# Adaptive-norm block with spatial gating, state-space branch and output projection

A Trainium2 kernel in Tile, and a series of changes to it. Each change is traced through the code, then its result is given.

The kernel normalises `x`, transposes and modulates it into `hfs` tiles, and multiplies it by column blocks of `w_in` with float32r operands split into a high and a low part; block sums (`t1` to `t4`) serve a seven-product matrix scheme. The first phase is a software pipeline: `first_products(n)` yields 12 times per step, and `prepare` and `sums` attach the next step's transposes, `matvec`, `modulation` and block sums to numbered points. PSUM pool `ps0` uses eight banks: two for `px`, one for `pm`, one for `pd`, and four for the two `accw` tiles. `pin` keeps the matmuls, transposes and loads in program order, and the framework adds semaphores and slot waits from the traced accesses. Later phases run weight pairs through `later`/`run_tasks` slots, then the state-space groups, the projections and the final normalisation.

## The inputs

The reference program's inputs, by name, type and shape:

~~~text
x: float32 [1, 1024, 1024]
c: float32 [1, 1024]
ada_w: float32 [1, 1024, 3072]
ada_b: float32 [1, 3072]
norm_w: float32 [1, 1024]
w_in: float32 [1, 1024, 11296]
gm_ln_w: float32 [1, 1024]
gm_ln_b: float32 [1, 1024]
gm_ws: float32 [1, 8, 128, 128]
gm_bs: float32 [1, 8, 128]
conv_w: float32 [1, 4, 4096]
conv_b: float32 [1, 4096]
dt_bias: float32 [1, 32]
a_log: float32 [1, 32]
d_skip: float32 [1, 32]
ssm_norm_w: float32 [1, 2048]
w_proj_a: float32 [1, 1024, 1024]
w_proj_b: float32 [1, 2048, 1024]
w_out: float32 [1, 1024, 1024]
final_norm_w: float32 [1024]
~~~

## The kernel

This version passes the check below. Parts that the changes do not touch are left out, as marked.

~~~python
from contextlib import ExitStack
import concourse.bass as bass
import concourse.tile as tile
from concourse import mybir
from concourse._compat import with_exitstack
from concourse.masks import make_identity
F32 = mybir.dt.float32
F32R = mybir.dt.float32r
I32 = mybir.dt.int32
AF = mybir.ActivationFunctionType
ALU = mybir.AluOpType
PSUM = bass.MemoryType.PSUM
DRAM = bass.MemoryType.DRAM
P = 128
D = 1024
S = 1024
KT = D // P
NCH = S // P
NG = 8
HPG = 4
NH = 32
HD = 64
EPS = 1e-6
COL_U, COL_V, COL_ZG = 0, 1024, 2048
COL_Z = 3072
COL_XBC = 5120
COL_DT = 9216
COL_GA, COL_GB = 9248, 10272
# ... lines 29 to 35 left out
):
    nc = tc.nc
    V, A, G, PE = nc.vector, nc.scalar, nc.gpsimd, nc.tensor
# ... lines 39 to 42 left out
    dram = ctx.enter_context(tc.tile_pool(name="dram", bufs=1, space=DRAM))
    def dt_(shape, name):
        return dram.tile(shape, F32, name=name, tag=name)
# ... lines 46 to 54 left out
    wb_d = [dram.tile([P, 5, 2, 512], F32, name=f"wb_d{k}", tag=f"wb_d{k}") for k in range(KT)]
    s_d = [dt_([P, 4, 6, 256], f"s_d{g}") for g in range(NG)]
    const = ctx.enter_context(tc.tile_pool(name="const", bufs=1))
    def cst(shape, name, dt=F32):
        return const.tile(shape, dt, name=name, tag=name)
    edge = ctx.enter_context(tc.tile_pool(name="edge", bufs=1, side="right"))
    def edg(shape, name):
        return edge.tile(shape, F32, name=name, tag=name)
    pin = tc.keep_in_program_order
    def mm(acc, l, r, first=True, last=True):
        pin(PE.matmul(acc, l, r, start=first, stop=last))
    def tp(dst, src, idn):
        pin(PE.transpose(dst, src, idn))
    def f32(t):
        return t.bitcast(F32)
    def load(dst, src):
        pin(nc.sync.dma_start(dst, src))
    def store(dst, src):
        nc.scalar.dma_start(dst, src)
# ... lines 74 to 100 left out
    cd = cst([P, NCH * NH], "cd")
    ssq = cst([P, NG * NCH + 24], "ssq")
    conv_wt = cwt.rearrange("p (k i) -> p k i", k=4)
    conv_bt = par2[:, 0:32]
# ... lines 105 to 107 left out
    hpool = tc.tile_pool(name="hpool", bufs=1, reuse_waits="tile")
    hp = hpool.__enter__()
    BN = ("b11", "t1", "t2", "b22", "t3", "b21", "t4")
    bop = {}
    for nm in BN:
        bop[nm] = [[hp.tile([P, 512], F32R, name=f"{nm}{v}{k}", tag=f"{nm}{v}{k}") for k in range(4)] for v in "hl"]
    KS = (0, 4, 1, 5, 2, 6, 3, 7)
    W0 = 256
    NB0 = 2
    ps0 = tc.tile_pool(name="ps0", bufs=1, space=PSUM)
    psum0 = ps0.__enter__()
    def ax(name, tag="pm"):
        return psum0.tile([P, 512], F32, name=name, tag=tag, bufs=2 if tag == "px" else 1)
    hfs = {}
    def last_split(nm):
        hi, lo, t = bop[nm][0][3], bop[nm][1][3], hfs[{"t1": (3, 0), "t2": (7, 1), "t3": (3, 1), "t4": (7, 0)}[nm]]
        pin(A.copy(hi, t))
        pin(V.tensor_sub(lo, t, f32(hi)))
    w4pool = tc.tile_pool(name="w4pool", bufs=1, side="right", reuse_waits="tile")
    w4p = w4pool.__enter__()
    w4 = [w4p, 6]
    def wide(name, dt=F32):
        return w4[0].tile([P, S], dt, name=name, tag="w4", bufs=w4[1])
    with tc.tile_pool(name="p0", bufs=1, reuse_waits="tile") as p0:
        pxs = {(0, 0): ax("px0_0", "px")}
        pp = ax("pp")
        pd = ax("pd", "pd")
        accw = [psum0.tile([P, 1024], F32, name=f"acc{i}", tag=f"acc{i}") for i in range(NB0)]
        accs = [[t[:, 0:512], t[:, 512:1024]] for t in accw]
        xt = [p0.tile([P, D], F32, name=f"x{t}", tag=f"x{t}") for t in range(NCH)]
        aw, wk = {}, {}
        pms, mds, hhs = {}, {}, {}
        def aw_tile(n):
            return p0.tile([P, KT, 2, P], F32, name=f"aw{n}", tag="aw", bufs=2)
        hf2 = {}
        def hf_tile(k, h):
            if k not in hf2:
                hf2[k] = wide(f"hf{k}")
            return hf2[k][:, h * 512 : (h + 1) * 512]
        aw[0] = aw_tile(0)
        hfs[0, 0] = hf_tile(0, 0)
        pk = p0.tile([P, P], F32, name="pk", tag="pk")
        V.memset(pk, 0.0)
        scz = p0.tile([P, KT, 32], F32, name="scz", tag="scz")
        V.memset(scz, 0.0)
        pkb = p0.tile([P, 2, P], F32, name="pkb", tag="pkb")
        V.memset(pkb[:, 0], 0.0)
        at = 0
        for src, n in [(c, 8), (norm_w, 8), (ada_b, 24)]:
            load(pk[at : at + n, :], src[0].rearrange("(r q) -> r q", q=P))
            at += n
        def load_aw(n):
            k = KS[n]
# ... lines 161 to 165 left out
        def load_w0(n):
            k = KS[n]
            raw = p0.tile([P, W0], F32, name=f"w0r{n}", tag="w0r", bufs=2)
            hi = p0.tile([P, W0], F32R, name=f"w0h{n}", tag="w0h", bufs=2)
            lo = p0.tile([P, W0], F32R, name=f"w0l{n}", tag="w0l", bufs=2)
            load(raw, w_in[k * P : (k + 1) * P, COL_GA : COL_GA + W0])
            wk[n] = (raw, hi, lo)
        def split_w0(n):
            raw, hi, lo = wk[n]
            pin(A.copy(hi, raw))
            pin(V.tensor_sub(lo, raw, f32(hi)))
        def load_x(ts):
            for t in ts:
                load(xt[t], x[t * P : (t + 1) * P, :])
        load_x(range(4))
        load_aw(0)
        load_w0(0)
        load_x(range(4, NCH))
        load_aw(1)
        load_w0(1)
        wd = p0.tile([P, KT, NH], F32, name="wd", tag="wd")
        def late_loads():
            load(wd, w_in[:, COL_DT : COL_DT + NH].rearrange("(k p) c -> p k c", p=P))
            at = 0
            for src, n in [(conv_b, 32), (ssm_norm_w, 16), (gm_ln_w, 8), (gm_ln_b, 8)]:
                load(pkb[at : at + n, 0], src[0].rearrange("(r q) -> r q", q=P))
                at += n
            load(pkb[:, 1], conv_w[0].rearrange("k (i q) -> (k i) q", q=P))
        def warm(n):
            for _ in range(n):
                mm(pd[:, 0:P], ident, ones)
        tp(pp[:, 0:P], pk, ident)
        pin(V.tensor_copy(par, pp[:, 0:P]))
        warm(36)
        pin(V.tensor_scalar_add(par[:, 24:32], par[:, 24:32], 1.0))
        pin(A.activation(sc, par[:, 0:8], AF.Tanh, scale=0.5))
        pin(V.scalar_tensor_tensor(sc, sc, 1.0, par[:, 0:8], op0=ALU.add, op1=ALU.mult))
        pin(V.tensor_scalar_mul(sc, sc, 0.5))
        pin(V.tensor_copy(scz[:, :, 0:1], sc.unsqueeze(2)))
        def matvec(n):
            pms[n] = pm = ax(f"pm{n}")
            for i in range(KT):
                q = i % 4
                mm(pm[32 * q : 32 * q + 32, 0:256], scz[:, i, :], aw[n][:, i].rearrange("p j c -> p (j c)"),
                   i < 4, i >= 4)
            row = p0.tile([P, 256], F32, name=f"row{n}", tag="row", bufs=2)
            pin(A.copy(row, pm[:, 0:256]))
            mds[n] = row
        def modulation(n):
            k, pm, row = KS[n], pms[n], mds[n]
            for j in range(2):
                mm(pm[:, 256 + j : 257 + j], row[:, j * P : (j + 1) * P], ones[:, 0:1])
            md = p0.tile([P, 2], F32, name=f"md{n}", tag="md", bufs=3)
            pin(V.tensor_add(md[:, 0:1], pm[:, 256:257], par[:, 16 + k : 17 + k]))
            pin(V.scalar_tensor_tensor(md[:, 1:2], pm[:, 257:258], par[:, 24 + k : 25 + k], par[:, 8 + k : 9 + k],
                                       op0=ALU.add, op1=ALU.mult))
            mds[n] = md
        def transposes(n, h):
            k = KS[n]
            px = pxs[n, h] if n + h == 0 else ax(f"px{n}_{h}", "px")
            for i in range(4):
                tp(px[:, i * P : (i + 1) * P], xt[4 * h + i][:, k * P : (k + 1) * P], ident)
            pxs[n, h] = px
        def rows_of_h(n, h):
            k, md, px = KS[n], mds[n], pxs[n, h]
            if k < 4 and h:
                b12 = wide(f"b12_{k}", F32R)
                hh, hl = b12[:, 0:512], b12[:, 512:1024]
            else:
                nm = ("b11" if k < 4 else ("b21", "b22")[h])
                hh, hl = bop[nm][0][k % 4], bop[nm][1][k % 4]
            if n + h:
                hfs[k, h] = hf_tile(k, h)
            hf = hfs[k, h]
            if n + h:
                for t in (hh, hf):
                    pin(A.activation(t, px, AF.Identity, scale=md[:, 1:2], bias=md[:, 0:1]))
            else:
                pin(V.tensor_scalar(hf, px, md[:, 1:2], md[:, 0:1], op0=ALU.mult, op1=ALU.add))
                pin(V.tensor_copy(hh, hf))
            pin(V.tensor_sub(hl, hf, f32(hh)))
            hhs[n, h] = (hh, hl)
        def t_split(nm, k, t):
            hi, lo = bop[nm][0][k], bop[nm][1][k]
            A.copy(hi, t)
            V.tensor_sub(lo, t, f32(hi))
        def t_first(k):
            b11, b12 = hfs[k, 0], hfs[k, 1]
            V.tensor_sub(b11, b12, b11)
            t_split("t1", k, b11)
        def t_second(k):
            b11, b12, b22 = hfs[k, 0], hfs[k, 1], hfs[k + 4, 1]
            V.tensor_sub(b12, b22, b12)
            V.tensor_sub(b22, b22, b11)
        def t_third(k):
            b21, b22 = hfs[k + 4, 0], hfs[k + 4, 1]
            V.tensor_sub(b21, b21, b22)
            t_split("t2", k, b22)
        def t_parts(k):
            t_split("t3", k, hfs[k, 1])
            t_split("t4", k, hfs[k + 4, 0])
        def last_sums(step):
            b11, b12, b21, b22 = hfs[3, 0], hfs[3, 1], hfs.get((7, 0)), hfs.get((7, 1))
            if step == 0:
# ... lines 270 to 276 left out
        def first_products(n):
            raw, wh, wl = wk[n]
            for h in halves(n):
                hh, hl = hhs[n, h]
                for lw, r in ((wh, hh), (wl, hh), (wh, hl)):
                    for i, c0 in enumerate((0, P)):
                        mm(accs[i][h], lw[:, c0 : c0 + P], r, n == 0 and lw is wh and r is hh,
                           n == KT - 1 and r is hl)
                        yield
        def dt_products(k):
            for q, (kk, h) in enumerate(((k, 0), (k + 4, 0), (k, 1), (k + 4, 1))):
                mm(pd[32 * q : 32 * q + 32, :], wd[:, kk, :], hfs[kk, h], k == 0, k == 3)
        def halves(n):
            return (0, 1) if KS[n] < 4 or n == 1 else (1, 0)
        sq0 = p0.tile([P, NCH], F32, name="sq0", tag="sq0")
        rs = p0.tile([P, NCH], F32, name="rs", tag="rs")
        junk = p0.tile([P, D], F32, name="junk", tag="junk")
        def square(t):
            pin(A.activation(junk, xt[t], AF.Square, accum_out=sq0[:, t : t + 1]))
        def factors(a, b):
            bs = slice(a, b)
            pin(V.tensor_scalar(sq0[:, bs], sq0[:, bs], 1.0 / D, EPS, op0=ALU.mult, op1=ALU.add))
            pin(G.tensor_tensor(rs[:, bs], sq0[:, bs], nhalf[:, bs], op=ALU.pow))
        def normed(t, half, eng):
            part = xt[t][:, half * 512 : (half + 1) * 512]
            if eng is A:
                pin(A.mul(part, part, rs[:, t : t + 1]))
            else:
                pin(V.tensor_scalar_mul(part, part, rs[:, t : t + 1]))
        def squares(a, b):
            for t in range(a, b):
                square(t)
            factors(a, b)
        squares(0, 3)
        squares(3, 4)
        for half in range(2):
            for t in range(4):
                normed(t, half, V)
        transposes(0, 0)
        split_w0(0)
        matvec(0)
        load_aw(2)
        load_w0(2)
        late_loads()
        transposes(1, 0)
        warm(2)
        modulation(0)
        rows_of_h(0, 0)
        squares(4, 7)
        for t in (4, 5):
            normed(t, 0, V)
        squares(7, 8)
        for t in (6, 7):
            normed(t, 0, V)
        warm(8)
        start = first_products(0)
        for _ in range(6):
            next(start)
        warm(6)
        matvec(1)
        for t in (4, 5):
            normed(t, 1, V)
        transposes(0, 1)
        modulation(1)
        rows_of_h(0, 1)
        split_w0(1)
        for t in (6, 7):
            normed(t, 1, V)
        for _ in range(4):
            next(start)
        rows_of_h(1, 0)
        for _ in start:
            pass
        def prepare(n):
            a, b = halves(n)
            if n == 2:
                return {
                    4: lambda: (transposes(1, 1), rows_of_h(1, 1), matvec(n)),
                    8: lambda: (transposes(n, a), modulation(n), transposes(n, b), rows_of_h(n, a), rows_of_h(n, b)),
                }
            return {
                2: lambda: (matvec(n), transposes(n, a)),
                7: lambda: (modulation(n), transposes(n, b), rows_of_h(n, a), rows_of_h(n, b)),
            }
        def small_parameters():
            pp = ax("pp1")
            for i in range(2):
                tp(pp[:, i * P : (i + 1) * P], pkb[:, i], ident)
            for i in range(2):
                pin(V.tensor_copy((par2, cwt)[i], pp[:, i * P : (i + 1) * P]))
            for hh in range(2):
                part = slice(hh * HD, (hh + 1) * HD)
                pin(V.tensor_copy(dskt[part, :], dsk.rearrange("p (i h) -> p i h", h=2)[part, :, hh]))
        sums = {(7, 9): [(last_sums, 0)], (7, 10): [(last_sums, 1)], (7, 11): [(last_sums, 2)]}
        sums |= {(5, 5): [(t_first, 2)], (5, 9): [(t_second, 2)], (6, 2): [(t_third, 2)], (6, 4): [(t_parts, 2)]}
        for k in range(2):
            sums[2 * k + 1, 5 if k else 9] = [(t_first, k)]
            sums[2 * k + 1, 9 if k else 11] = [(t_second, k)]
            sums[2 * k + 2, 5] = [(t_third, k)]
            sums[2 * k + 2, 9] = [(t_parts, k)]
        for k in range(4):
            sums[2 * k + 1, (8, 2, 2, 8)[k]] = [(dt_products, k)]
        for n in range(1, KT):
            todo = prepare(n + 1) if n + 1 < KT else {}
            for at, _ in enumerate(first_products(n), 1):
                if at == 1 and n + 2 < KT:
                    load_aw(n + 2)
                    load_w0(n + 2)
                if at == 1 and n == 1:
                    load(dtb, dt_bias.to_broadcast([P, NH]))
                    load(abc, a_log.to_broadcast([P, NH]))
                    load(dsk, d_skip.to_broadcast([P, NH]))
                if at in todo:
                    todo[at]()
                for f, kk in sums.get((n, at), ()):
                    f(kk)
                if at == 2 and n < KT - 1:
                    split_w0(n + 1)
                if n == 4 and at == 12:
                    small_parameters()
    wpool = tc.tile_pool(name="wpool", bufs=1, reuse_waits="tile")
    wp = wpool.__enter__()
    wspool = tc.tile_pool(name="wspool", bufs=1, reuse_waits="tile")
    wsp = wspool.__enter__()
    gmpool = tc.tile_pool(name="gmpool", bufs=1, side="right", reuse_waits="tile")
    gm = gmpool.__enter__()
    gxpool = tc.tile_pool(name="gxpool", bufs=1, side="right", reuse_waits="tile")
    gx = gxpool.__enter__()
    def first_gate(i):
        sg = wide(f"sg{i}")
        for h in range(2):
            A.activation(sg[:, h * 512 : (h + 1) * 512], accs[i][h], AF.Tanh, scale=0.5)
        later(2 + i, store, th_d[i * P : (i + 1) * P, :], sg)
    def first_dt():
        dtt = wide("dtt")[:, 0:512]
        pin(V.tensor_copy(dtt, pd))
        later(2, store, dt_d, dtt)
    def bank(name):
        if pairs_done:
            pairs_done.append(name)
            if len(pairs_done) % 4 == 2:
                return psum.tile([P, 512], F32, name=name, tag="px", bufs=2)
        return psum.tile([P, 512], F32, name=name, tag="bk", bufs=6)
    tasks = []
    slot = [0]
    def later(delay, f, *a):
        tasks.append((slot[0] + delay, f, a))
    def run_tasks():
        slot[0] += 1
        due = [t for t in tasks if t[0] <= slot[0]]
        for t in due:
            tasks.remove(t)
            t[1](*t[2])
    def wt(name, tag, bufs, dt=F32R):
        return (wsp if tag == "ws" else wp).tile([P, 512], dt, name=name, tag=tag, bufs=bufs)
    def pair_weights(name, c1, c2):
# ... lines 433 to 438 left out
        s3 = a["21"]
        parts = {"p1": a["11"], "p5": s1, "p6": s2, "p3": s4, "p2": a["12"], "p7": s3, "p4": a["22"]}
        ops = {}
        def parts_of(*nms):
# ... lines 443 to 451 left out
        V.tensor_sub(s3, a["11"], s3)
        parts_of("p1", "p5", "p6", "p3", "p2", "p7", "p4")
        return ops
    def product(ps, l, bn, first=True):
        (lh, ll), (rh, rl) = l, bop[bn]
        for n, (lw, r) in enumerate(((lh, rh), (lh, rl), (ll, rh))):
            for k in range(4):
                pin(PE.matmul(ps, lw[:, k * P : (k + 1) * P], r[k], start=first and n + k == 0,
                              stop=n == 2 and k == 3, skip_group_check=not first))
        run_tasks()
    pending, pairs_done = [], []
    def pair(name, ops, done1, done2, after=None, whole=False):
        keep = pin if name in first_c1 and not p2r else lambda i: i
        after = after or (lambda n: None)
        def out(f, *a):
            with tc.high_priority():
                keep(f(*a))
        def p2():
            pz = bank(f"z{name}")
            product(pz, ops["p2"], "b21")
            out(V.tensor_add, c1[:, 0:512], c1[:, 0:512], pz)
        px = psum.tile([P, 512], F32, name=f"x{name}", tag="px", bufs=2)
        product(px, ops["p1"], "b11")
        c1 = first_c1.pop(name) if name in first_c1 else wide(f"c1{name}")
        out(A.copy, c1[:, 0:512], px)
# ... lines 477 to 480 left out
        p5 = c2[:, 512:1024] if p2r else gm.tile([P, 512], F32, name=f"p5{name}", tag="p5")
# ... lines 482 to 506 left out
        def p4():
            product(px, ops["p4"], "t4", False)
            out(A.copy, c2[:, 0:512], px)
            done2(c2)
# ... lines 511 to 514 left out
    bsb = gm.tile([P, D], F32, name="bsb", tag="bsb")
    first_c1 = {}
    wst = None
    bst = gx.tile([P, NCH, 2, 6], F32, name="bst", tag="bst")
    mv = gx.tile([P, NCH, 2], F32, name="mv", tag="mv")
    vr = gx.tile([P, 3, NCH], F32, name="vr", tag="vr")
    def dt_part1():
        dtt = wide("dtt2")
        load(dtt[:, 0:512], dt_d)
        sm1 = wide("sm1").rearrange("p (a n) -> p a n", a=4)
        sm2 = wide("sm2").rearrange("p (a n) -> p a n", a=4)
        later(2, dt_part1a, dtt, sm1, sm2)
# ... lines 527 to 590 left out
    def mix_weights():
# ... lines 592 to 594 left out
        G.affine_select(out=wsn, in_=wsn, compare_op=ALU.is_ge, fill=0.0, base=0,
                        pattern=[[0, NG], [-1, P]], channel_multiplier=1)
        later(4, mix_weights2, wsn)
    def mix_weights2(wsn):
        nonlocal wst
        wst = gx.tile([P, NG, P], F32, name="wst", tag="wst")
        for q in range(2):
            pw = bank(f"pw{q}")
            for i in range(4):
                tp(pw[:, i * P : (i + 1) * P], wsn[:, q * 4 + i, :], ident)
            V.tensor_copy(wst[:, q * 4 : q * 4 + 4, :], pw.rearrange("p (a b) -> p a b", a=4))
        later(3, mix_weights3)
    def mix_weights3():
        for q in range(2):
            pr = bank(f"prs{q}")
            mm(pr, ones, wst[:, q * 4 : q * 4 + 4, :].rearrange("p a b -> p (a b)"))
            for i in range(4):
                g = q * 4 + i
# ... lines 613 to 616 left out
    def gate_part(ks):
# ... lines 618 to 626 left out
        if ks[-1] == KT - 1:
            gb = gm.tile([P, D], F32, name="gb", tag="bsb")
            load(gb, ada_b[:, 2048:3072].to_broadcast([P, D]))
            later(7, gate_part2, gb)
    def gate_part2(gb):
        for n in range(2):
            pg = bank(f"pg{n}")
            ns = slice(n * 512, (n + 1) * 512)
            mm(pg, ones, gacc[0][:, ns])
            V.tensor_add(gb[:, ns], pg, gb[:, ns])
        V.tensor_scalar_mul(gb, gb, 0.5)
        for i in range(8):
            later(10 + 11 * i + 33 * (i > 5), gated_weights, gb, i)
    WO = {"b11": 0, "b21": 1, "b22": 2, "t3": 3, "t1": 4, "t4": 5, "t2": 6}
# ... lines 641 to 652 left out
    def gated_parts(i, r4):
        gated_store(i, r4[:, 1:4], 0, 3)
        later(1, gated_sums, i, r4)
    def gated_sums(i, r4):
        for d, a, b in ((1, 0, 1), (0, 3, 0), (3, 3, 1), (2, 2, 3)):
            V.tensor_sub(r4[:, d], r4[:, a], r4[:, b])
        later(1, gated_store, i, r4, 3, 7)
    def gated_store(i, t, a, b):
        j, q = divmod(i, 2)
        store(wo_d[j][:, a:b, q * 256 : (q + 1) * 256], t)
    WB = {"p5": 0, "p7": 1, "p6": 2, "p3": 3, "p4": 4}
    halves_b = [(k, j) for k in range(KT) for j in range(2)]
    wbr = {}
    def wb_load(i):
        k, j = halves_b[i]
        wbr[i] = raw = pre.tile([P, 4, 2 * P], F32, name=f"wbr{i}", tag="wbr")
        for k0, t in ((k, raw[:, 0:4:3]), (k + KT, raw[:, 1:3])):
            load(t, w_proj_b[k0 * P : (k0 + 1) * P, :].rearrange("p (b j c) -> p j b c", b=2, j=2)[:, j])
    def wb_parts(i, name, at, n, t):
        hl = pre.tile([P, n, 2, 2 * P], F32R, name=f"{name}{at}_{i}", tag=name)
        A.copy(hl[:, :, 0], t)
        later(1, wb_low, i, hl, at, n, t)
    def wb_low(i, hl, at, n, t):
        k, j = halves_b[i]
        V.tensor_sub(hl[:, :, 1], t, f32(hl[:, :, 0]))
        store(wb_d[k][:, at : at + n, :, j * 2 * P : (j + 1) * 2 * P], f32(hl))
    def wb_quarter(i):
        wb_parts(i, "wba", 4, 1, wbr[i][:, 2:3])
        later(1, wb_sums, i)
    def wb_sums(i):
        raw = wbr.pop(i)
        a11, a12, a22, a21 = (raw[:, n] for n in range(4))
        V.tensor_add(a22, a22, a21)
        V.tensor_sub(a21, a11, a21)
        V.tensor_sub(a11, a22, a11)
        V.tensor_sub(a12, a12, a11)
        wb_parts(i, "wbb", 0, 2, raw[:, 2:4])
        later(2, wb_parts, i, "wbb", 2, 2, raw[:, 0:2])
    def v_block():
        V_OPS = (("p1", "b11", "x"), ("p5", "t1", "y"), ("p6", "t2", "x"), ("p3", "b22", "y"), ("p7", "t3", "x"),
                 ("p2", "b21", "y"), ("p4", "t4", "x"))
        units = [(nm, k) for nm, _, _ in V_OPS for k in range(4)]
        kept, wops, pair_of = {}, {}, {}
        early = 6
        def quadrant(nm, k):
            r, c = {"11": (0, 0), "21": (0, 1), "22": (4, 1), "12": (4, 0)}[nm]
            w = wt(f"av{nm}_{k}", "ws", 8, F32)
            load(w, w_in[(r + k) * P : (r + k + 1) * P, COL_V + c * 512 : COL_V + (c + 1) * 512])
            return w
        def loads(u):
            nm, k = units[u]
            live[0] += 2 if nm in ("p5", "p7") else 1
            pair_of[u] = [quadrant(q, k) for q in {"p1": ("11",), "p5": ("21", "22"), "p6": ("11",), "p3": ("12",),
                                                    "p7": ("11", "21"), "p2": ("12",), "p4": ("22",)}[nm]]
        def operands(u):
            nm, k = units[u]
            q = pair_of.pop(u)
            keep = pin if u < early else lambda i: i
            t = q[-1]
            if nm == "p5":
# ... lines 713 to 725 left out
            wops[u] = hi, lo
            live[0] -= {"p1": 1, "p5": 1, "p6": 1, "p3": 2, "p7": 2, "p2": 1, "p4": 1}[nm]
            ahead()
        live, loaded = [0], [0]
        def ahead():
            while loaded[0] < len(units) and live[0] + (2 if units[loaded[0]][0] in ("p5", "p7") else 1) <= 8:
                loads(loaded[0])
                loaded[0] += 1
        LEAD = 3
# ... lines 735 to 741 left out
        ps = {"x": [psum.tile([P, 512], F32, name=f"vx{j}", tag="px", bufs=2) for j in range(2)]}
        ps["x"] += [bank(f"vx{j}") for j in (2, 3)]
        res = {}
        def result(nm):
            res[nm] = [wide(f"v{nm}{i}") for i in range(2)]
        def part(nm, j):
            return res[nm][j // 2][:, j % 2 * 512 : (j % 2 + 1) * 512]
# ... lines 749 to 756 left out
        def emptied(nm):
            with tc.high_priority():
                for j in range(4):
                    b = ps["x" if nm in ("p1", "p6", "p7", "p4") else "y"][j]
                    if nm in ("p1", "p5", "p6", "p4"):
                        to = {"p1": "c11", "p5": "c22", "p6": "c12", "p4": "c21"}[nm]
                        if j == 0:
                            result(to)
# ... lines 765 to 771 left out
        for u, (nm, k) in enumerate(units):
            _, bn, pn = V_OPS[u // 4]
            if u == 4:
                ps["y"] = [bank(f"vy{j}") for j in range(4)]
            at = [(u, n, j) for j in range(4) for n in range(3)]
            if u == 0:
                ends = [(0, 2, 0), (0, 2, 1)] + [(0, n, j) for j in (2, 3) for n in range(3)]
                at = [(i, n, j) for i in range(2) for n in range(2) for j in range(2)] + ends
            elif u == 1:
                at = [(1, 2, 0), (1, 2, 1)] + [(1, n, j) for j in (2, 3) for n in range(3)]
            for i, n, j in at:
                (bh, bl), (wh, wl) = (bop[bn][v][units[i][1]] for v in range(2)), wops[i]
                l, r = ((bh, wh), (bl, wh), (bh, wl))[n]
# ... lines 785 to 804 left out
    def v_stats():
        for ch in range(NCH):
            V.bn_aggr(mv[:, ch, :], bst[:, ch])
        V.tensor_scalar_add(vr[:, 0, :], mv[:, :, 1], EPS)
        rsqrt(vr[:, 1, :], vr[:, 0, :], vr[:, 2, :])
        V.scalar_tensor_tensor(vr[:, 2, :], mv[:, :, 0], -1.0, vr[:, 1, :], op0=ALU.mult, op1=ALU.mult)
    vns = {}
    def mix_load(g):
        vns[g] = vn = wide(f"vm{g}")
        load(vn, v_d[g])
        for ch in range(NCH):
            cs = slice(ch * P, (ch + 1) * P)
            A.activation(vn[:, cs], vn[:, cs], AF.Identity, scale=vr[:, 1, ch : ch + 1], bias=vr[:, 2, ch : ch + 1])
# ... lines 818 to 831 left out
    def zg_done(g):
        def done(cz):
            A.activation(cz, cz, AF.Silu)
            V.tensor_mul(vns[g], cz, vns[g])
        return done
    def u_done(g):
        def done(cu):
            A.activation(cu, cu, AF.Gelu_apprx_tanh)
            V.tensor_mul(cu, cu, vns[g])
            store(ya_d[g], cu)
        return done
# ... lines 843 to 852 left out
    def z_done(g, j):
        def done(cz):
            A.activation(cz, cz, AF.Silu)
            store(s_d[g][:, :, 4 + j, :], cz.rearrange("p (s t) -> p s t", s=4))
        return done
    def gate_done(i):
        def done(cg):
            A.activation(cg, cg, AF.Tanh, scale=0.5)
            store(th_d[i * P : (i + 1) * P, :], cg)
        return done
    def gcol(i):
        return (COL_GA if i < 8 else COL_GB) + (i % 8) * P
# ... lines 865 to 886 left out
    def fac(t, g, s):
        return t.rearrange("p (c h) -> p c h", h=NH)[:, 2 * s : 2 * s + 2, HPG * g : HPG * (g + 1)]
    NSET = 5
    nstep, nst = [0], [0]
    class Group:
        def __init__(self, g):
            self.g, self.pre, self.st, self.yz, self.y = g, {}, None, {}, {}
        def fetch(self, s):
# ... lines 895 to 898 left out
            dcy = pool.tile([P, HPG, 2, P], F32, name=f"dcy{nm}", tag="dcy", bufs=b)
            load(dcy.rearrange("p h i l -> p (h i l)"),
                 acs_d[g, s].rearrange("h t -> (h t)").unsqueeze(0).to_broadcast([P, HPG * 256]))
            sl = pool.tile([P, 6, 256], F32, name=f"sl{nm}", tag="sl", bufs=b)
            load(sl, s_d[g][:, s])
            if n < 2:
                ea = p2r.tile([P, 2, 256], F32, name=f"ea{nm}", tag="ea", bufs=2)
# ... lines 906 to 921 left out
        def prep(self, s):
# ... lines 923 to 933 left out
            for v, f in (("xd", dthq), ("xe", dde)):
                t = p2x.tile([P, 512], F32, name=f"{v}{nm}", tag=v, bufs=3)
# ... lines 936 to 940 left out
            bn = p2x.tile([P, 256], F32, name=f"bn{nm}", tag="bn", bufs=3)
            A.copy(bn, pc[:, 256:512])
            self.pre[s] = (sl, dcy, bn, xs[0], xs[1], ea)
        def front(self, s):
# ... lines 945 to 958 left out
            for i in range(2 if s < NCH // 2 - 1 else 1):
                pool, tag, b = st_r[nst[0] % 4 if nst[0] % 4 < 3 else 2]
                nst[0] += 1
                s2 = pool.tile([P, 512 if pool is hp else 256], F32, name=f"st{nm}_{i}", tag=tag, bufs=b)[:, 0:256]
# ... lines 963 to 981 left out
        def evacuate(self, s, yi, yn):
            g, nm = self.g, f"{self.g}_{s}"
            sl, ea = self.pre[s][0], self.pre[s][5]
            if s % 2 == 0:
                self.yz[s // 2] = p2r.tile([P, 2, 512], F32, name=f"yz{nm}", tag="w4", bufs=4)
# ... lines 987 to 1009 left out
        def squares(self, yz, sq):
            for j in range(2):
                A.activation(sq[j], yz[:, j], AF.Square)
            G.tensor_add(sq[0], sq[0], sq[1])
        def post2(self, q, sq):
# ... lines 1015 to 1022 left out
            if q == 1:
                c8 = slice(g * NCH, (g + 1) * NCH)
                G.tensor_tensor(ssq[:, c8], ssq[:, c8], nhalf, op=ALU.pow)
                if g < NG - 2:
                    later(8, self.post3)
        def post3(self):
            g = self.g
            pr = rows_bank[0](f"pr{g}")
            tp(pr[0:NCH, 0:P], ssq[:, g * NCH : (g + 1) * NCH], ident)
            row = (cwt, tri)[g % 2][0:NCH, :]
            V.tensor_copy(row, pr[0:NCH, 0:P])
            store(rs_d[g].rearrange("o (c p) -> (o c) p", p=P), row)
# ... lines 1035 to 1038 left out
    def fetch(n):
        while done_f[0] < min(n, len(order)):
            g, s = order[done_f[0]]
            groups[g].fetch(s)
            done_f[0] += 1
    def decays(n):
        while done_d[0] < min(n, len(order)):
            g, s = order[done_d[0]]
            groups[g].decay(s)
            done_d[0] += 1
    def start_ssd():
        fetch(2)
        for n in range(2):
            later(3 + 5 * n, decays, n + 1)
            g, s = order[n]
            later(13 + n, groups[g].prep, s)
    def stats():
        v_stats()
        mix_load(0)
# ... lines 1058 to 1063 left out
    def take(name, tag=None, dt=F32R):
        return hp.tile([P, 512], dt, name=name, tag=tag or room.pop(0))
    def ring(n):
        return [room.pop(0) for _ in range(n)], [0]
    def turn(r, name, dt=F32R):
        tags, at = r
        at[0] += 1
        return take(name, tags[(at[0] - 1) % len(tags)], dt)
    def ya_load(k):
        ya_tags[k] = tags = [room.pop(0) for _ in range(4)]
        yh, yl = ([take(f"y{v}{k}{i}", tags[2 * n + i]) for i in range(2)] for n, v in enumerate("hl"))
        for i in range(2):
            load(f32(yl[i]), ya_d[k][:, i * 512 : (i + 1) * 512])
        ya_raw[k] = yh, yl
# ... lines 1078 to 1119 left out
    NPRE = 16
    pre = None
    p2r = ps1 = psum = None
    def open_banks():
        nonlocal ps1, psum
        ps0.__exit__(None, None, None)
        ps1 = tc.tile_pool(name="ps1", bufs=1, space=PSUM, reuse_waits="tile")
        psum = ps1.__enter__()
    v_block()
    ops = pair_weights(*todo[0][:3])
    for n, (name, _, _, d1, d2, g) in enumerate(todo):
        if n == 0:
            later(5, stats)
        if n == NPRE:
            gxpool.__exit__(None, None, None)
            prepool = tc.tile_pool(name="prepool", bufs=1, side="right", reuse_waits="tile")
            pre = prepool.__enter__()
            wb_load(0)
            for i in range(len(halves_b)):
                if i:
                    later(9 * i, wb_load, i)
                later(4 + 9 * i, wb_quarter, i)
        if n == len(jobs):
            while tasks:
                run_tasks()
            prepool.__exit__(None, None, None)
            gmpool.__exit__(None, None, None)
            w4pool.__exit__(None, None, None)
            p2rpool = tc.tile_pool(name="p2r", bufs=1, side="right", reuse_waits="tile")
            p2r = p2rpool.__enter__()
            w4[:] = [p2r, 4]
            first_c1[name] = wide(f"c1{name}")
        if n < len(todo) - 1:
            nxt = pair_weights(*todo[n + 1][:3])
        if n + 2 == len(todo):
            wspool.__exit__(None, None, None)
            p2xpool = tc.tile_pool(name="p2x", bufs=1, side="right", reuse_waits="tile")
            p2x = p2xpool.__enter__()
            start_ssd()
        if g is not None:
            later(1 if g else 3, mix, g)
            if g + 1 < NG:
                later(7, mix_load, g + 1)
        if n + 1 == len(todo):
            pair(name, ops, lambda t: held.append((d1, t)), lambda t: held.append((d2, t)), beside, True)
        else:
            pair(name, ops, d1, d2, None, n == len(jobs) - 1)
        ops = nxt
    wpool.__exit__(None, None, None)
    p2qpool = tc.tile_pool(name="p2q", bufs=1, side="right", reuse_waits="tile")
    p2q = p2qpool.__enter__()
    def proj_a():
        for dd in range(KT):
# ... lines 1173 to 1180 left out
            for k in range(KT):
# ... lines 1182 to 1184 left out
                for n, (lw, r) in enumerate(((wh, yh), (wh, yl), (wl, yh))):
                    for h in range(2):
                        mm(pms[h], lw[:, ks], r[h], k + n == 0, k == KT - 1 and n == 2)
                    yield
                if k == 1 and dd + 1 < KT:
                    wa_block(dd + 1)
            keep = pin if dd == KT - 1 else lambda i: i
            for h in range(2):
                keep(V.scalar_tensor_tensor(ths[h], ths[h], 1.0, pms[h], op0=ALU.add, op1=ALU.mult))
# ... lines 1194 to 1213 left out
    def draw(n):
        for _ in range(n):
            left[0] -= next(fill, 1) is None
    def item(f, s):
        with tc.high_priority():
            f(s)
        run_tasks()
    def step(n, *fs):
        for f in fs:
            item(getattr(groups[order[n][0]], f), order[n][1])
    draw(6)
    for n in range(2):
# ... lines 1226 to 1244 left out
    def banks(name, c):
        return [psb.tile([P, 512], F32, name=f"{name}{j}", tag=f"b{c}{j}") for j in range(4)]
    big_r = [0]
    def big(name, dt=F32):
        pool, tag, b = ((p2r, "dcy", 2), (p2q, "dcy", 3), (p2q, "dcy", 3), (p2q, "dcy", 3), (p2r, "w4", 4),
                        (p2r, "w4", 4), (p2r, "dcy", 2), (p2r, "w4", 4), (p2r, "w4", 4))[big_r[0] % 9]
        big_r[0] += 1
        return pool.tile([P, S], dt, name=name, tag=tag, bufs=b)
    tags_of = {}
    def slot_tile(name, dt=F32):
        tag = room.pop(0)
        t = hp.tile([P, 512], dt, name=name, tag=tag)
        tags_of[name] = tag
        return t
    def give(name):
        room.append(tags_of.pop(name))
    n_gate = [0]
    def gate_slot(name):
        n_gate[0] += 1
        pool, tag, b = ((p2x, "xd", 3), (p2x, "xe", 3), (p2r, "ea", 2), (p2x, "xd", 3), (p2x, "xe", 3), (p2x, "xd", 3),
                        (p2x, "xe", 3), (p2r, "ea", 2))[n_gate[0] % 8]
        return pool.tile([P, 512], F32, name=name, tag=tag, bufs=b)
# ... lines 1267 to 1277 left out
    def y_norm(n, h):
        t = yt[n, h]
        V.scalar_tensor_tensor(t, t, snw[:, n : n + 1], rbs[n // 2, h], op0=ALU.mult, op1=ALU.mult)
# ... lines 1281 to 1344 left out
    def place(name):
        if not places and m_sl:
            pool, b = m_sl.pop(0)
            t = pool.tile([P, 3, 512], F32R, name=f"m{name}", tag="sl", bufs=b)
# ... lines 1349 to 1356 left out
    GATES = {"p5": (0, 1), "p7": (4, 1), "p2": (0, 0), "p4": (4, 0)}
    raw, opa, opb, freed = {}, {}, {}, {}
    def split(nm, j, last=True):
# ... lines 1360 to 1363 left out
        opa[nm, j], freed[nm, j] = (hi[0], lo[0]), [hi, lo]
        if last and name:
            give(name)
    def merged(b, h, c, name):
# ... lines 1368 to 1385 left out
    def fourth(j):
        s4 = slot_tile(f"s4_{j}")
        V.tensor_sub(s4, raw["a12", j][0], raw["s2", j][0])
        raw["s4", j] = s4, f"s4_{j}"
    wor = {}
    def wo_load(nm, j):
        wor[nm, j] = t = slot_tile(f"wl{nm}{j}", F32R)
        load(f32(t), wo_d[j][:, WO[nm]])
    def wo_split(nm, j):
        hi, t = place(f"wh{nm}{j}"), wor.pop((nm, j))
        A.copy(hi[0], f32(t))
        V.tensor_sub(t, f32(t), f32(hi[0]))
        opb[nm, j] = [hi, (t, f"wl{nm}{j}")]
    rows = {}
    def row_load(t):
        rows[t] = big(f"r{t}")
        load(rows[t], x[t * P : (t + 1) * P, :])
    LEAD, LOAD = 4, 6
    def ahead(u):
        if u + LOAD < len(units):
            loads(u + LOAD)
        if u + LEAD < len(units):
            operands(u + LEAD)
# ... lines 1409 to 1417 left out
    ps3 = tc.tile_pool(name="ps3", bufs=1, space=PSUM, reuse_waits="tile")
    psb = ps3.__enter__()
    psx = psy = None
    sums, more = {}, []
    BESIDE = [(j // 2, wo_load, ("b11", j)) for j in range(4)] + [(2 + j, wo_load, ("t1", j)) for j in range(4)]
    BESIDE += [(2 + j, wo_split, ("b11", j)) for j in range(4)]
    BESIDE += [(3 + j, row_load, (j,)) for j in range(5)] + [(j + 4, split, ("s1", j - 1)) for j in (1, 3)]
    for u, (nm, k) in enumerate(units):
        if k == 0:
            if nm == "p1":
                first = {t: psb.tile([P, 512], F32, name=f"{t}p", tag=f"b{t}") for t in ('y2', 'y0', 'x0', 'x1', 'x2', 'y3', 'x3', 'y1')}
                psx, psy = ([first[f"{v}{j}"] for j in range(4)] for v in "xy")
                rows_bank[0] = lambda name: psy[("pq6_1", "pq7_1", "pr6", "pr7").index(name)]
            elif nm in ("p5", "p2"):
                psy = banks(f"y{nm}", "y")
            ps = psy if nm in ("p2", "p5", "p3") else psx
        multiply(u, ps)
        ahead(u)
        if nm == "p1" and k in (1, 2):
            late = groups[NG - 3 + k]
            late.post2(1, late.late)
        if nm == "p1" and k == 2:
            for tags, _ in (y1_r, ym_r):
                room.extend(tags)
        if nm == "p1" and k in (4, 6):
            groups[NG - 4 + k // 2].post3()
        if nm == "p2" and k == 4:
            room.extend(rb_r[0])
        if k % 2 and nm in GATES:
            gate_load(GATES[nm][0] + k // 2, GATES[nm][1])
        if nm == "p4":
            for at, f, a in BESIDE:
                if at == k:
                    f(*a)
        if nm in ("p7", "p2", "p4") and k % 2 == (nm != "p4"):
            merged(*more.pop(0))
        if k == KT - 1:
            for j in range(4):
                with tc.high_priority():
                    if nm in ("p1", "p3", "p5"):
                        t = slot_tile(f"{nm}_{j}")
                        A.copy(t, (psx if nm == "p1" else psy)[j])
                        sums[nm, j] = t
                    if nm == "p6":
                        V.tensor_add(sums["p3", j], sums["p3", j], psx[j])
                    elif nm == "p5":
                        V.tensor_add(sums["p3", j], sums["p3", j], sums["p5", j])
                        more.append((j, 1, sums["p3", j], f"p3_{j}"))
                    elif nm == "p7":
                        V.tensor_add(sums["p5", j], sums["p5", j], psx[j])
                        more.append((4 + j, 1, sums["p5", j], f"p5_{j}"))
                    elif nm == "p2":
                        V.tensor_add(sums["p1", j], sums["p1", j], psy[j])
                        more.append((j, 0, sums["p1", j], f"p1_{j}"))
                    elif nm == "p4":
                        merged(4 + j, 0, None, None)
# ... lines 1474 to 1486 left out
    def out_products(ps, nm, bn, j, t, cs, first):
        tsl = slice(t * P, (t + 1) * P)
        (ah, al), (bh, bl) = opa[nm, j], [p[0] for p in opb[bn, j]]
        for n, (a, b) in enumerate(((ah, bh), (ah, bl), (al, bh))):
            pin(PE.matmul(ps, a[:, tsl], b[:, cs], start=first and n + j == 0, stop=n == 2 and j == 3,
                          skip_group_check=not first))
    def used(nm, bn, j):
        for p in freed.pop((nm, j)) + opb.pop((bn, j)):
            leave(p)
    def collect(t, c, ps, done):
# ... lines 1497 to 1500 left out
        if done:
            A.activation(junk, r[:, cs], AF.Square, accum_out=part[:, 8 * c + t : 8 * c + t + 1])
            if c and t < 4:
                G.tensor_mul(r[:, cs], r[:, cs], fnw[:, cs])
    def finish(t, y):
# ... lines 1506 to 1518 left out
    PRODUCTS = (("a11", "b11", "x", True, 0, 0, False), ("s1", "t1", "y", True, 4, 1, False),
# ... lines 1520 to 1523 left out
    LOADS = {"a11": ("t2",), "s1": ("t3",), "s2": ("t4", "b22"), "s3": ("b21",)}
    SPLITS = {"a11": ("t1",), "s1": ("t2",), "s2": ("t3",), "s3": ("t4", "b22"), "a22": ("b21",)}
# ... lines 1526 to 1566 left out
    def last_add(t, ps, cs, total):
        r = rows[t]
        pin(V.tensor_add(r[:, cs], r[:, cs], ps))
        pin(A.activation(junk[:, cs], r[:, cs], AF.Square, accum_out=total))
# ... lines 1571 to 1605 left out
_INS = ["x", "c", "ada_w", "ada_b", "norm_w", "w_in", "gm_ln_w", "gm_ln_b", "gm_ws", "gm_bs", "conv_w", "conv_b",
        "dt_bias", "a_log", "d_skip", "ssm_norm_w", "w_proj_a", "w_proj_b", "w_out", "final_norm_w"]
_OUTS = [((1, 1024, 1024), "float32")]
def kernel(**inputs):
# ... lines 1610 to 1616 left out
    for name in _INS:
        a = _np.ascontiguousarray(inputs[name])
        arrays[f"in_{name}_dram"] = a
        args.append(nc.dram_tensor(f"in_{name}_dram", a.shape, _mybir.dt.from_np(a.dtype), kind="ExternalInput").ap())
    for i, (shape, dtype) in enumerate(_OUTS):
        dt = _mybir.dt.from_np(_np.dtype(dtype))
        args.append(nc.dram_tensor(f"out_{i}_dram", shape, dt, kind="ExternalOutput").ap())
# ... lines 1624 to 1629 left out
~~~

## The check

Each version is built for the chip and then run in the instruction-level simulator with its race detector on. The run must end, and the outputs must be finite and agree with the reference within bounds. A version can fail by a data race (a PSUM bank conflict among them), a semaphore race, a deadlock, NaN or inf, wrong values, a read of memory that it has not written, or a refusal by the build. The simulator fills memory that was never written with NaN and refuses most reads of bytes that still belong to an earlier tile. Tile gives a tile its slot at its first write; tiles of one tag take their slots in the order in which the code first writes them, while other ready work may be reordered; a deadlock over slots is found when the kernel is built.

## Change 1, to the kernel above

~~~diff
--- before.py
+++ after.py
@@ -347,12 +347,14 @@
         rows_of_h(1, 0)
         for _ in start:
             pass
+        warm(3)
         def prepare(n):
             a, b = halves(n)
             if n == 2:
                 return {
-                    4: lambda: (transposes(1, 1), rows_of_h(1, 1), matvec(n)),
-                    8: lambda: (transposes(n, a), modulation(n), transposes(n, b), rows_of_h(n, a), rows_of_h(n, b)),
+                    3: lambda: (transposes(1, 1), rows_of_h(1, 1)),
+                    5: lambda: (matvec(n), transposes(n, a)),
+                    9: lambda: (modulation(n), transposes(n, b), rows_of_h(n, a), rows_of_h(n, b)),
                 }
             return {
                 2: lambda: (matvec(n), transposes(n, a)),
@@ -687,7 +689,7 @@
         V.tensor_sub(a11, a22, a11)
         V.tensor_sub(a12, a12, a11)
         wb_parts(i, "wbb", 0, 2, raw[:, 2:4])
-        later(2, wb_parts, i, "wbb", 2, 2, raw[:, 0:2])
+        later(3, wb_parts, i, "wbb", 2, 2, raw[:, 0:2])
     def v_block():
         V_OPS = (("p1", "b11", "x"), ("p5", "t1", "y"), ("p6", "t2", "x"), ("p3", "b22", "y"), ("p7", "t3", "x"),
                  ("p2", "b21", "y"), ("p4", "t4", "x"))
@@ -1137,8 +1139,8 @@
             wb_load(0)
             for i in range(len(halves_b)):
                 if i:
-                    later(9 * i, wb_load, i)
-                later(4 + 9 * i, wb_quarter, i)
+                    later(43 * i // 5, wb_load, i)
+                later(3 + 43 * i // 5, wb_quarter, i)
         if n == len(jobs):
             while tasks:
                 run_tasks()
~~~

The change adds `warm(3)` after the first products, spreads the preparation of step 2 over three points, and shifts the delays and spacing of `wb_load`, `wb_quarter` and the last `wb_parts`. Two things are to be checked: whether the next `wbr` tile can take its slot once `wb_low` has read the old one, and whether `hhs[1, 1]` is set before `first_products(1)` needs it.

`prepool` has `bufs=1`, so `wbr` has one slot. With L = 43*i//5, `wb_quarter` runs at slot L+3, `wb_sums` at L+4, the last `wb_parts` at L+7 and its `wb_low` at L+8. Successive loads are 8 or 9 slots apart. At a gap of 8, `wb_load` of the next tile is due at L+8 too and runs first, having entered `tasks` earlier. Its pinned DMA waits for the slot. The old tile's last reader, `V.tensor_sub(hl[:, :, 1], t, f32(hl[:, :, 0]))`, is not pinned. It needs the old `raw` and an `hl` whose `wbb` slot is freed by the `store` traced at L+5. That chain contains no part of the waiting load, so it completes and the slot passes on.

`halves(1)` is `(0, 1)`, so `first_products(1)` looks up `hhs[1, 1]` when resumed after point 6. Point 3 runs `rows_of_h(1, 1)`, which sets it, using `mds[1]` from the earlier `modulation(1)`. The added `warm(3)` writes `pd` before `dt_products(0)` at point 8 restarts all four quadrants.

Verdict: it passes the check.

Result: the version passed the check.

## Change 2, on top of change 1

~~~diff
--- before.py
+++ after.py
@@ -193,7 +193,7 @@
             load(pkb[:, 1], conv_w[0].rearrange("k (i q) -> (k i) q", q=P))
         def warm(n):
             for _ in range(n):
-                mm(pd[:, 0:P], ident, ones)
+                mm(accs[1][1][:, 0:P], ident, ones)
         tp(pp[:, 0:P], pk, ident)
         pin(V.tensor_copy(par, pp[:, 0:P]))
         warm(36)
@@ -347,14 +347,12 @@
         rows_of_h(1, 0)
         for _ in start:
             pass
-        warm(3)
         def prepare(n):
             a, b = halves(n)
             if n == 2:
                 return {
-                    3: lambda: (transposes(1, 1), rows_of_h(1, 1)),
-                    5: lambda: (matvec(n), transposes(n, a)),
-                    9: lambda: (modulation(n), transposes(n, b), rows_of_h(n, a), rows_of_h(n, b)),
+                    4: lambda: (transposes(1, 1), rows_of_h(1, 1), matvec(n)),
+                    8: lambda: (transposes(n, a), modulation(n), transposes(n, b), rows_of_h(n, a), rows_of_h(n, b)),
                 }
             return {
                 2: lambda: (matvec(n), transposes(n, a)),
~~~

The change points the `warm` matmuls at `accs[1][1]` instead of `pd`, removes the later `warm(3)`, and returns step 2 of `prepare` to two points. Two things are to be checked: whether every `warm` write to `accs[1][1]` precedes the `first=True` matmul of `first_products(0)` there, and whether `rows_of_h(1, 1)` sets `hhs[1, 1]` before `first_products(1)` enters its second half.

The calls `warm(36)`, `warm(2)` and `warm(8)` stand before `start = first_products(0)`, and `warm(6)` stands after six `next(start)` calls. `halves(0)` is `(0, 1)`, so those six products all belong to half 0 and write `accs[0][0]` and `accs[1][0]`. Each half of an `accw` tile is 512 float32 values, one 2 KiB bank, so `accs[1][1]` is a bank of its own. Its first product is the eighth, with `lw is wh and r is hh` true and hence `start=True`. `mm` is pinned, and the Trainium skill's page "TensorE: Matmul & The Clock Gate" states that matmuls start and complete in program order. All 52 `warm` writes therefore land earlier, and the eighth product overwrites all 512 columns. The `warm(3)` after the twelfth product is gone.

`first_products(1)` yields six times for half 0 and looks up `hhs[1, 1]` on resuming after point 6. `rows_of_h(1, 1)` runs at point 4, with `mds[1]` set and `xt[4]` to `xt[7]` normalised in both halves before the loop. The entry exists two points early.

Verdict: it passes the check.

Result: the version passed the check.

## Change 3, on top of change 2

~~~diff
--- before.py
+++ after.py
@@ -193,7 +193,7 @@
             load(pkb[:, 1], conv_w[0].rearrange("k (i q) -> (k i) q", q=P))
         def warm(n):
             for _ in range(n):
-                mm(accs[1][1][:, 0:P], ident, ones)
+                mm(pd[:, 0:P], ident, ones)
         tp(pp[:, 0:P], pk, ident)
         pin(V.tensor_copy(par, pp[:, 0:P]))
         warm(36)
@@ -375,7 +375,7 @@
             sums[2 * k + 2, 5] = [(t_third, k)]
             sums[2 * k + 2, 9] = [(t_parts, k)]
         for k in range(4):
-            sums[2 * k + 1, (8, 2, 2, 8)[k]] = [(dt_products, k)]
+            sums[2 * k + 1, (11, 7, 7, 4)[k]] = [(dt_products, k)]
         for n in range(1, KT):
             todo = prepare(n + 1) if n + 1 < KT else {}
             for at, _ in enumerate(first_products(n), 1):
@@ -392,7 +392,7 @@
                     f(kk)
                 if at == 2 and n < KT - 1:
                     split_w0(n + 1)
-                if n == 4 and at == 12:
+                if n == 4 and at == 6:
                     small_parameters()
     wpool = tc.tile_pool(name="wpool", bufs=1, reuse_waits="tile")
     wp = wpool.__enter__()
~~~

The change returns `warm` to `pd`, moves the four `dt_products` calls to other points, and calls `small_parameters` at point 6 of step 4. Two things are to be checked: whether `pp1` can take the `pm` slot at that point given `modulation(5)`'s use of `pm5`, and whether `sums` keeps every step and runs `dt_products` before `t_first` rewrites the `hfs` tiles it reads.

In step 4 `prepare(5)` puts `matvec(5)` at point 2 and `modulation(5)` at point 7. `pm5` and `pp1` both come from `ax` with tag `pm`, which has `bufs=1`. At point 2 `pm5` takes the only slot. At point 6 `small_parameters` issues `tp(pp[:, i * P : (i + 1) * P], pkb[:, i], ident)`, the first write of `pp1`, which waits for that slot. `pm5` gives it up only after its last accessors, the matmuls into `pm[:, 256 + j : 257 + j]` and the vector reads of them in `modulation(5)`. Those matmuls are pinned behind the transpose on PE. The transpose waits for the slot, the slot for the matmuls, and the matmuls for the transpose.

In `sums`, `t_second(0)` sits at key `(1, 11)`, and the assignment for `dt_products(0)` replaces it. `t_first` runs at `(1, 9)`, `(3, 5)` and `(5, 5)`, ahead of `dt_products` at `(1, 11)`, `(3, 7)` and `(5, 7)`, so rewritten `hfs` tiles would be read. These two further faults concern values and need a run; the slot circle is met first, at build.

Verdict: it deadlocks.

Result: the version deadlocked.

~~~text
DeadlockException: Deadlock detected!
Tile pp1_677 (needed by I-678, InstMatmult from kernel.py::67) is waiting for a slot of tag 'pm' of pool 'ps0' (bufs=1); all of that tag's slots are held by pm5_652.
If the tiles on a line above must be live at the same time, raise bufs= for their tag or give some of them another tag.
  line 1624, in kernel: with _tile.TileContext(nc, schedule_with_timeline_sim=True) as tc:
~~~

## Change 4, on top of change 1

~~~diff
--- before.py
+++ after.py
@@ -369,11 +369,11 @@
             for hh in range(2):
                 part = slice(hh * HD, (hh + 1) * HD)
                 pin(V.tensor_copy(dskt[part, :], dsk.rearrange("p (i h) -> p i h", h=2)[part, :, hh]))
-        sums = {(7, 9): [(last_sums, 0)], (7, 10): [(last_sums, 1)], (7, 11): [(last_sums, 2)]}
+        sums = {(7, 5): [(last_sums, 0)], (7, 6): [(last_sums, 1)], (7, 8): [(last_sums, 2)]}
         sums |= {(5, 5): [(t_first, 2)], (5, 9): [(t_second, 2)], (6, 2): [(t_third, 2)], (6, 4): [(t_parts, 2)]}
         for k in range(2):
-            sums[2 * k + 1, 5 if k else 9] = [(t_first, k)]
-            sums[2 * k + 1, 9 if k else 11] = [(t_second, k)]
+            sums[2 * k + 1, 5] = [(t_first, k)]
+            sums[2 * k + 1, 9] = [(t_second, k)]
             sums[2 * k + 2, 5] = [(t_third, k)]
             sums[2 * k + 2, 9] = [(t_parts, k)]
         for k in range(4):
~~~

The change moves the three `last_sums` steps earlier in step 7 and gives `t_first` and `t_second` points 5 and 9 for both values of `k`. Two things are to be checked: whether `dt_products(0)` reads `hfs[0, 0]` before `t_first(0)` rewrites it, and whether the `last_sums` entry at key `(7, 8)` remains in `sums` after the `dt_products` assignments.

`sums[1, 5]` now holds `t_first(0)`, whose `V.tensor_sub(b11, b12, b11)` writes `hfs[0, 0]` in place. `dt_products(0)` stays at `(1, 8)` and multiplies `wd[:, 0, :]` by `hfs[0, 0]` into `pd[0:32, :]`. Point 5 is traced before point 8, so the framework records a read after a write and makes the matmul wait for the subtraction. The matmul therefore reads second half minus first half of the tokens instead of the first half. In the version it starts from, `t_first(0)` stood at point 9. `first_dt` later copies `pd` out, so the wrong sums reach the `dt` values.

`sums` first receives `(7, 8): [(last_sums, 2)]`. The later loop reaches `k = 3`, where `2 * k + 1` is 7 and `(8, 2, 2, 8)[k]` is 8, and plain assignment replaces that list with `[(dt_products, 3)]`. `last_sums(2)` is never called, a second fault; the first is met in step 1, this one in step 7. Every access is still ordered as traced, so there is no race: the results are simply wrong.

Verdict: it gives wrong values.

Result: the version gave wrong values.

~~~text
output 0 (1, 1024, 1024): relative error 3.015e-01 (under 2e-2 is asked for); farthest at (0, 374, 468): -2.3804025650024414 for 2.3046436309814453
~~~

## Change 5, on top of change 2

~~~diff
--- before.py
+++ after.py
@@ -193,7 +193,7 @@
             load(pkb[:, 1], conv_w[0].rearrange("k (i q) -> (k i) q", q=P))
         def warm(n):
             for _ in range(n):
-                mm(accs[1][1][:, 0:P], ident, ones)
+                mm(pd[:, 0:P], ident, ones)
         tp(pp[:, 0:P], pk, ident)
         pin(V.tensor_copy(par, pp[:, 0:P]))
         warm(36)
~~~

The change points the `warm` matmuls back at `pd` instead of `accs[1][1]`. Two things are to be checked: whether every `warm` write to `pd` comes before the starting matmuls of `dt_products(0)` in all four quadrants, and whether the first write to each bank of `accs` is a `first=True` matmul of `first_products(0)`.

`warm(36)`, `warm(2)`, `warm(8)` and `warm(6)` all stand before `for n in range(1, KT):`, giving 52 pinned matmuls into `pd[:, 0:P]`. `dt_products(0)` runs inside that loop at key `(1, 8)`. Its four matmuls write `pd[32 * q : 32 * q + 32, :]` for `q` from 0 to 3 with `k == 0` as the first flag, each 512 columns wide. By the Trainium skill's page "PSUM — Partial Sum Buffer", such a matmul clears the written bits of its bank in its own 32-partition quadrant and overwrites. The four cover 128 partitions and the whole bank, so no warm value remains when `dt_products(1)` to `dt_products(3)` add to it.

The two `accw` tiles are 1024 float32 values wide, so the four `accs` are four banks. `first_products(0)` visits half 0, then half 1. Products 1 and 2 open `accs[0][0]` and `accs[1][0]`; products 7 and 8 open `accs[0][1]` and `accs[1][1]`. For those four, `n == 0 and lw is wh and r is hh` is true. Every later product adds to a bank opened with `start=True`.

Verdict: it passes the check.

Result: the version passed the check.

## Change 6, on top of change 1

~~~diff
--- before.py
+++ after.py
@@ -193,7 +193,7 @@
             load(pkb[:, 1], conv_w[0].rearrange("k (i q) -> (k i) q", q=P))
         def warm(n):
             for _ in range(n):
-                mm(pd[:, 0:P], ident, ones)
+                mm(accs[1][1][:, 0:P], ident, ones)
         tp(pp[:, 0:P], pk, ident)
         pin(V.tensor_copy(par, pp[:, 0:P]))
         warm(36)
@@ -369,15 +369,15 @@
             for hh in range(2):
                 part = slice(hh * HD, (hh + 1) * HD)
                 pin(V.tensor_copy(dskt[part, :], dsk.rearrange("p (i h) -> p i h", h=2)[part, :, hh]))
-        sums = {(7, 9): [(last_sums, 0)], (7, 10): [(last_sums, 1)], (7, 11): [(last_sums, 2)]}
+        sums = {(7, 5): [(last_sums, 0)], (7, 6): [(last_sums, 1)], (7, 8): [(last_sums, 2)]}
         sums |= {(5, 5): [(t_first, 2)], (5, 9): [(t_second, 2)], (6, 2): [(t_third, 2)], (6, 4): [(t_parts, 2)]}
         for k in range(2):
-            sums[2 * k + 1, 5 if k else 9] = [(t_first, k)]
-            sums[2 * k + 1, 9 if k else 11] = [(t_second, k)]
+            sums[2 * k + 1, 5] = [(t_first, k)]
+            sums[2 * k + 1, 9] = [(t_second, k)]
             sums[2 * k + 2, 5] = [(t_third, k)]
             sums[2 * k + 2, 9] = [(t_parts, k)]
         for k in range(4):
-            sums[2 * k + 1, (8, 2, 2, 8)[k]] = [(dt_products, k)]
+            sums[2 * k + 1, (11, 7, 7, 4)[k]] = [(dt_products, k)]
         for n in range(1, KT):
             todo = prepare(n + 1) if n + 1 < KT else {}
             for at, _ in enumerate(first_products(n), 1):
@@ -394,7 +394,7 @@
                     f(kk)
                 if at == 2 and n < KT - 1:
                     split_w0(n + 1)
-                if n == 4 and at == 12:
+                if n == 4 and at == 6:
                     small_parameters()
     wpool = tc.tile_pool(name="wpool", bufs=1, reuse_waits="tile")
     wp = wpool.__enter__()
@@ -1140,7 +1140,7 @@
             for i in range(len(halves_b)):
                 if i:
                     later(43 * i // 5, wb_load, i)
-                later(3 + 43 * i // 5, wb_quarter, i)
+                later(2 + 43 * i // 5, wb_quarter, i)
         if n == len(jobs):
             while tasks:
                 run_tasks()
@@ -1441,8 +1441,8 @@
         if nm == "p1" and k == 2:
             for tags, _ in (y1_r, ym_r):
                 room.extend(tags)
-        if nm == "p1" and k in (4, 6):
-            groups[NG - 4 + k // 2].post3()
+        if nm == "p1" and k in (3, 4):
+            groups[NG - 5 + k].post3()
         if nm == "p2" and k == 4:
             room.extend(rb_r[0])
         if k % 2 and nm in GATES:
~~~

The change points `warm` at `accs[1][1]` and retimes `last_sums`, `t_first`, `t_second`, `dt_products`, `small_parameters`, `wb_quarter` and `post3`. Two things are to be checked: whether no `warm` call writes `accs[1][1]` once `first_products(0)` has begun accumulating there, and whether `pp1` can take the `pm` slot at point 6 of step 4 given `modulation(5)`'s use of `pm5`.

`for _ in start: pass` finishes all 12 products of step 0, three of them in `accs[1][1]`, and the next line is `warm(3)` with `first=True`. By the Trainium skill's page "PSUM — Partial Sum Buffer", that clears the written bits of the whole bank. Step 1 would then overwrite columns 128 to 511 and add to the warm product in columns 0 to 127, losing step 0 there. `dt_products(0)` at `(1, 11)` also follows `t_first(0)` at `(1, 5)`, which rewrites `hfs[0, 0]`. Both faults need a run.

In step 4 `matvec(5)` at point 2 gives `pm5` the only slot of tag `pm`. At point 6 `small_parameters` makes the first write of `pp1`, a pinned transpose that waits for that slot. `pm5` still has accessors to come: the matmuls and vector reads of `modulation(5)` at point 7. Those matmuls are pinned behind the transpose on PE. The transpose waits for `pm5` to be released, and the release waits for matmuls behind the transpose. The build meets this before anything runs.

Verdict: it deadlocks.

Result: the version deadlocked.

~~~text
DeadlockException: Deadlock detected!
Tile pp1_682 (needed by I-683, InstMatmult from kernel.py::67) is waiting for a slot of tag 'pm' of pool 'ps0' (bufs=1); all of that tag's slots are held by pm5_657.
If the tiles on a line above must be live at the same time, raise bufs= for their tag or give some of them another tag.
  line 1626, in kernel: with _tile.TileContext(nc, schedule_with_timeline_sim=True) as tc:
~~~

## Change 7, on top of change 1

~~~diff
--- before.py
+++ after.py
@@ -323,27 +323,23 @@
         modulation(0)
         rows_of_h(0, 0)
         squares(4, 7)
-        for t in (4, 5):
-            normed(t, 0, V)
         squares(7, 8)
-        for t in (6, 7):
-            normed(t, 0, V)
         warm(8)
         start = first_products(0)
         for _ in range(6):
             next(start)
-        warm(6)
+        warm(8)
+        for half in range(2):
+            for t in range(4, NCH):
+                normed(t, half, V)
+        transposes(0, 1)
+        rows_of_h(0, 1)
+        warm(1)
         matvec(1)
-        for t in (4, 5):
-            normed(t, 1, V)
-        transposes(0, 1)
-        modulation(1)
-        rows_of_h(0, 1)
         split_w0(1)
-        for t in (6, 7):
-            normed(t, 1, V)
         for _ in range(4):
             next(start)
+        modulation(1)
         rows_of_h(1, 0)
         for _ in start:
             pass
@@ -394,7 +390,7 @@
                     f(kk)
                 if at == 2 and n < KT - 1:
                     split_w0(n + 1)
-                if n == 4 and at == 12:
+                if n == 4 and at == 9:
                     small_parameters()
     wpool = tc.tile_pool(name="wpool", bufs=1, reuse_waits="tile")
     wp = wpool.__enter__()
@@ -1140,7 +1136,7 @@
             for i in range(len(halves_b)):
                 if i:
                     later(43 * i // 5, wb_load, i)
-                later(3 + 43 * i // 5, wb_quarter, i)
+                later(2 + 43 * i // 5, wb_quarter, i)
         if n == len(jobs):
             while tasks:
                 run_tasks()
@@ -1441,8 +1437,8 @@
         if nm == "p1" and k == 2:
             for tags, _ in (y1_r, ym_r):
                 room.extend(tags)
-        if nm == "p1" and k in (4, 6):
-            groups[NG - 4 + k // 2].post3()
+        if nm == "p1" and k in (3, 4):
+            groups[NG - 5 + k].post3()
         if nm == "p2" and k == 4:
             room.extend(rb_r[0])
         if k % 2 and nm in GATES:
~~~

The change groups the `normed` calls, moves `transposes(0, 1)` and `rows_of_h(0, 1)` ahead of `matvec(1)`, delays `modulation(1)`, and runs `small_parameters`, `wb_quarter` and `post3` earlier. Two things are to be checked: whether `rows_of_h(0, 1)` has its `md` and normalised `xt` and sets `hhs[0, 1]` before `start` needs it, and whether `pm5` is finished with when `pp1` needs the `pm` slot.

`rows_of_h(0, 1)` takes `mds[0]`, which `modulation(0)` has replaced by `md` before `rows_of_h(0, 0)`. `squares(4, 7)` and `squares(7, 8)` set `rs` for tokens tiles 4 to 7, and the grouped loop calls `normed` on both halves of them before `transposes(0, 1)` reads `xt[4]` to `xt[7]`. `px0_1` needs one of two `px` slots; `px0_0` was last read in `rows_of_h(0, 0)`, while `px1_0` keeps the other until `rows_of_h(1, 0)`. The six `next(start)` calls cover half 0 only. `hhs[0, 1]` is looked up by the seventh, in the later `range(4)` loop, after `rows_of_h(0, 1)` has set it.

In step 4 `matvec(5)` runs at point 2 and `modulation(5)` at point 7. The last accessors of `pm5` are the two vector instructions there that read `pm[:, 256:257]` and `pm[:, 257:258]`. `small_parameters` runs at point 9, so every accessor of `pm5` precedes the pinned transposes into `pp1`. The single `pm` slot is released without anything behind `pp1`, and `matvec(6)` asks for it only in step 5.

Verdict: it passes the check.

Result: the version passed the check.
